# A change to a kernel

A Trainium2 kernel in Tile for eight cores. Each change is traced through the code before it is run; then its result is given, and at the end why.

## The inputs

From the reference program:

~~~python
D_MODEL = 1024
BATCH = 1
SEQ = 512
DEPTH = 1
DEC_BATCH = 1
DEC_SEQ = 1024
PAST_LEN = 128
HEAD_DIM = 64
HEADS_PER_GROUP = 8
ATTN_PATTERNS = ((128, 1), (512, 4), (2048, 16))
N_GROUPS = len(ATTN_PATTERNS)
N_ATTN_HEADS = N_GROUPS * HEADS_PER_GROUP
ATTN_WIDTH = N_ATTN_HEADS * HEAD_DIM
ATTN_OUT = HEADS_PER_GROUP * HEAD_DIM
SGU_WIDTH = D_MODEL
CHUNK = 128
SGU_GROUPS = 8
SGU_GROUP_DIM = SGU_WIDTH // SGU_GROUPS
D_FF = 4 * D_MODEL
IN_COLS = 3 * ATTN_WIDTH + 2 * SGU_WIDTH + 2 * D_MODEL
EPS = 1e-6
MASK_VALUE = -1e30
kernel_name = "gated_dilated_attn_sgu_encoder"
_drawn_inputs = setup_float32
def setup_float32(seed: int = 0) -> dict:
    key = jax.random.key(0)
    ks = jax.random.split(key, 16)
    f32 = jnp.float32
    def normal(k, shape, scale):
        return jax.random.normal(k, shape, f32) * scale
    return {
        "x_prompt": normal(ks[0], (BATCH, SEQ, D_MODEL), 1.0),
        "x_sample": normal(ks[1], (DEC_BATCH, DEC_SEQ, D_MODEL), 1.0),
        "g_mix": 1.0 + normal(ks[2], (DEPTH, D_MODEL), 0.02),
        "w_in": normal(ks[3], (DEPTH, D_MODEL, IN_COLS), D_MODEL ** -0.5),
        "w_s": normal(ks[4], (DEPTH, SGU_GROUPS, CHUNK, CHUNK), CHUNK ** -0.5),
        "b_s": 1.0 + normal(ks[5], (DEPTH, SGU_GROUPS, CHUNK), 0.02),
        "g_sgu": 1.0 + normal(ks[6], (DEPTH, SGU_WIDTH), 0.02),
        "w_branch_a": normal(ks[7], (DEPTH, ATTN_OUT, D_MODEL), ATTN_OUT ** -0.5),
        "w_branch_b": normal(ks[8], (DEPTH, SGU_WIDTH, D_MODEL), SGU_WIDTH ** -0.5),
        "w_out": normal(ks[9], (DEPTH, D_MODEL, D_MODEL), D_MODEL ** -0.5),
        "g_mlp": 1.0 + normal(ks[10], (DEPTH, D_MODEL), 0.02),
        "w_up": normal(ks[11], (DEPTH, D_MODEL, D_FF), D_MODEL ** -0.5),
        "w_down": normal(ks[12], (DEPTH, D_FF, D_MODEL), D_FF ** -0.5),
        "g_final": 1.0 + normal(ks[13], (D_MODEL,), 0.02),
    }
def setup_float32(seed=0):
    import zlib
    import numpy as np
    out = dict(_drawn_inputs(seed))
    spreads = {}
    factors = {'g_mix': 4.095, 'b_s': 29.71, 'g_sgu': 29.545, 'g_mlp': 15.338, 'g_final': 7.541}
    for name, (base, spread) in spreads.items():
        noise = np.random.default_rng([zlib.crc32(name.encode()), seed]).standard_normal(out[name].shape)
        drawn = base * np.exp(spread * noise) if base else spread * noise
        out[name] = __import__('jax').numpy.asarray(drawn.astype(out[name].dtype))
    for name, factor in factors.items():
        out[name] = (out[name] * factor).astype(out[name].dtype)
    return out
def setup_inputs():
    return {k: jnp.asarray(v).astype(jnp.bfloat16) for k, v in setup_float32(0).items()}
~~~

## The kernel

This version passes the check below. Parts that the changes do not touch are left out, as marked.

~~~python
import numpy as np
import ml_dtypes
import concourse.bass as bass
import concourse.tile as tile
from concourse import mybir
from concourse.dve_ops import TENSOR_TENSOR_REDUCE, TENSOR_TENSOR_REDUCE_ADD_MIN
from concourse.kernels.custom_comms.mesh import (
    tile_mesh_allgather_device,
    tile_mesh_alltoall_device,
)
BF = mybir.dt.bfloat16
F32 = mybir.dt.float32
# ... lines 13 to 15 left out
EPS = 1e-6
NEG = -1e30
ALL = ("core_a", "core_b", "hbm")
GRP = [list(range(8))]
AW = 1536
def input_shard_spec():
    return {
        "w_s": (None, ALL, None, None),
        "b_s": (None, ALL, None),
        "g_sgu": (None, ALL),
    }
def _tables():
    i = np.arange(128)[:, None]
    c = np.arange(256)[None, :]
    rel = np.abs(c - 64 - i)
    t256 = np.where(rel <= 64, -rel, NEG)
    q = np.arange(128)[None, :]
    d = np.abs(i - q)
    bnd = np.where(((i < 64) != (q < 64)) & (d <= 64), -d, NEG)
    g2s = np.where(i // 64 == q // 64, -d, NEG)
    g2p = np.where(i // 32 == q // 32, -d, NEG)
# ... lines 37 to 52 stand in the diff
    RB = RA + 40 * KB
    RC = RB + 53 * KB
    with tc.sbuf_pool(name="big", bufs=1) as pool, tc.psum_pool(name="ps", bufs=1) as psum:
        cur = {"r0": R0, "ra": RA, "rb": RB, "rc": RC}
        lim = {"r0": RA, "ra": RB, "rb": RC, "rc": RC + 65 * KB}
        def T(region, name, shape, dtype=BF):
            n = int(np.prod(shape[1:])) * mybir.dt.size(dtype)
            n = (n + 31) // 32 * 32
            off = cur[region]
            cur[region] += n
            assert cur[region] <= lim[region], (region, name, cur[region] - lim[region])
            return pool.tile(shape, dtype, name=name, tag=name, offset=off)
        def PS(tag, shape, dtype=F32):
# ... lines 66 to 152 stand in the diff
            s.va12 = T("rc", "va12" + name, [128, nb, 2, 128])
            s.va1b = T("rc", "va1b" + name, [128, 4, 128]) if nb == 8 else None
            s.uT = T("rc", "uT" + name, [128, n])
            s.vs = T("rc", "vs" + name, [128, nb, 128])
            s.ss = T("rc", "ss" + name, [128, nb], F32)
            s.ssg = T("r0", "ssg" + name, [128, 8, nb], F32)
            s.sg = T("rc", "sg" + name, [128, 8, 2, tok])
            s.su = T("rc", "su" + name, [128, 8, tok])
            s.sa = T("rc", "sa" + name, [64, 8, tok])
# ... lines 162 to 176 stand in the diff
        pT = [T("rc", f"pT{i}", [128, 512]) for i in range(3)]
        gt = [pf[0]]
# ... lines 179 to 206 stand in the diff
            if g == 0:
                return t[0:64, 512 * c : 512 * c + 512], None
            d = 4 if g == 1 else 16
# ... lines 210 to 216 stand in the diff
                    nc.tensor.matmul(ps[:], wt[:, k, col : col + 128], rhs(k), start=k == 0, stop=k == 7)
                return ps
            def evac(dst, g, src, eng, scale):
                out, d = order(s, g, dst, c)
                if d is not None:
                    src = src.rearrange("p (j r) -> p j r", r=d)
                if eng == "act":
                    nc.scalar.activation(out, src, ACT.Copy, scale=scale)
                else:
                    nc.vector.tensor_scalar(out, src, scale, None, ALU.mult)
            ps = mm(0)
            evac(s.q[0], 0, ps[0:64, :], "act", 0.125)
            evac(s.q[1], 1, ps[64:128, :], "dve", 0.125)
            ps = mm(128)
            evac(s.q[2], 2, ps[0:64, :], "act", 0.125)
            evac(s.k[0], 0, ps[64:128, :], "dve", 1.0)
            ps = mm(256)
            evac(s.k[1], 1, ps[0:64, :], "act", 1.0)
            evac(s.k[2], 2, ps[64:128, :], "dve", 1.0)
            ps = mm(384)
            w = 128
            nc.scalar.activation(
                res(s.vT[0:64, :], 4)[:, 128 * c : 128 * c + 128, :],
                ps[0:64, :].rearrange("p (j r) -> p j r", r=4), ACT.Copy)
            nc.vector.tensor_copy(
                res(s.vT[64:128, :], 16)[:, 32 * c : 32 * c + 32, :],
                ps[64:128, :].rearrange("p (j r) -> p j r", r=16))
# ... lines 244 to 267 stand in the diff
                nc.vector.custom_op(
                    TENSOR_TENSOR_REDUCE, out=junk[:, 0:128], in0=s.vs[:, b + j, :], in1=s.vs[:, b + j, :],
                    s0=0.0, s1=1.0, accum_out=s.ss[:, b + j : b + j + 1])
        def v_rest(s):
            nb = s.nb
            nc.vector.tensor_copy(s.va0b[0:64, :, 0:64], s.va0[64:128, 0 : nb - 1, 0:64])
            nc.vector.tensor_copy(s.va0b[64:128, :, 0:64], s.va0[0:64, 1:nb, 0:64])
            for i0 in range(0, nb, 4):
                ps = PS("at", [128, 4, 2, 64], BF)
                for i in range(4):
                    nc.tensor.transpose(ps[:, i, :, :].rearrange("p a b -> p (a b)"), s.vT[:, 128 * (i0 + i) : 128 * (i0 + i) + 128], ident[:])
                nc.vector.tensor_copy(s.va12[:, i0 : i0 + 4, :, 0:64], ps[:])
            if nb == 8:
                v = s.va12[:].rearrange("p (r h) g e -> p r h g e", h=2)
                nc.vector.tensor_copy(s.va1b[0:64, :, 0:64], v[64:128, :, 0, 0, 0:64])
                nc.vector.tensor_copy(s.va1b[64:128, :, 0:64], v[0:64, :, 1, 0, 0:64])
        def s1(s):
            nb, n = s.nb, s.n
            s.nm = T("r0", "nm" + s.name, [128, 3 * nb], F32)
            s.nmb = T("r0", "nmb" + s.name, [128, 3 * nb])
            jobs = []
            for b in range(nb):
                lo, hi = max(0, 128 * b - 64), min(n, 128 * b + 192)
                jobs.append((0, b, lo, hi, bias0[:, lo - 128 * b + 64 : hi - 128 * b + 64], b))
            for i in range(nb):
                if nb == 8:
                    r, h = i // 2, i % 2
                    lo, hi = (0, 192) if h == 0 else (64, 256)
                    off = lo - 128 * h + 64
                    jobs.append((1, i, 256 * r + lo, 256 * r + hi, bias1[:, off : off + 192], nb + i))
                else:
                    jobs.append((1, i, 128 * i, 128 * i + 128, bias1[:, 64:192], nb + i))
            for i in range(nb):
                jobs.append((2, i, 128 * i, 128 * i + 128, s.bias2[:], 2 * nb + i))
# ... lines 302 to 308 stand in the diff
                        s0=3e38, s1=-1.0, accum_out=s.nm[:, col : col + 1])
            nc.vector.tensor_copy(s.nmb[:], s.nm[:])
        def outcols(s, g, i, half):
            if g == 0:
                return [(i // 4, lambda a, i=i: a[:, 128 * (i % 4) : 128 * (i % 4) + 128], lambda p: p)]
            if g == 1:
                r, c = (i // 2, i % 2) if s.nb == 8 else (i, 0)
                return [(c, lambda a, r=r: a.rearrange("p (j r) -> p r j", r=4)[:, r, :], lambda p: p)]
            rn = 2 if s.nb == 8 else 4
            out = []
            for c in range(s.nch):
# ... lines 320 to 325 left out
        def rows(s):
            nb = s.nb
            for c in range(s.nch):
                R = []
                for g in range(3):
                    ps = PS("at", [128, 512])
                    for i in range(nb):
                        for cc, fo, fi in outcols(s, g, i, 0):
                            if cc == c:
                                col = g * nb + i
                                nc.tensor.matmul(fo(ps[:]), s.nmb[:, col : col + 1].to_broadcast([128, 128]), fi(ident[:]), start=True, stop=True)
                    R.append(ps)
                nc.scalar.activation(mrow[64:65, :], R[0][64:65, :], ACT.Copy)
                nc.vector.tensor_tensor(mrow[64:65, :], mrow[64:65, :], R[1][64:65, :], ALU.min)
                q0 = s.q[0][64:65, 512 * c : 512 * c + 512]
# ... lines 341 to 349 stand in the diff
            m0 = [(0, i, 128 * i, 128 * i, s.va0[:, i, :], outcols(s, 0, i, 0)) for i in range(nb)]
            b0 = []
            for i in range(nb - 1):
                lo = 128 * i + 64
                if i % 4 == 3:
                    oc = [(0, lambda a: a[:, 448:512], lambda p: p[:, 0:64]), (1, lambda a: a[:, 0:64], lambda p: p[:, 64:128])]
                else:
                    oc = [(i // 4, lambda a, o=128 * (i % 4) + 64: a[:, o : o + 128], lambda p: p)]
                b0.append((0, i, lo, lo, s.va0b[:, i, :], oc))
            m1 = [(1, i, 128 * i, 128 * i, s.va12[:, i, 0, :], outcols(s, 1, i, 0)) for i in range(nb)]
            b1 = []
            if nb == 8:
                for r in range(4):
                    lo = 256 * r + 64
# ... lines 364 to 367 left out
                    b1.append((1, r, lo, lo, s.va1b[:, r, :], oc))
            m2 = [(2, i, 128 * i, 128 * i, s.va12[:, i, 1, :], outcols(s, 2, i, 0)) for i in range(nb)]
            for lst, tb in ((m0, bias0[:, 64:192]), (b0, bnd0[:]), (m1, bias1[:, 64:192]), (b1, bnd1[:]), (m2, s.bias2[:])):
                for a in range(0, len(lst), 4):
                    groups.append((lst[a : a + 4], tb))
            acc = [PS("acc", [128, 512]) for _ in range(s.nch)]
            total = [0] * s.nch
            for lst, _ in groups:
                for t in lst:
                    for c, _, _ in t[5]:
                        total[c] += 1
            seen = [0] * s.nch
            for gi, (lst, tb) in enumerate(groups):
                m = len(lst)
                ps = PS("at", [128, 4, 128])
                for j, (g, i, ko, qo, va, oc) in enumerate(lst):
                    nc.tensor.matmul(ps[:, j, :], s.k[g][:, ko : ko + 128], s.q[g][:, qo : qo + 128], start=True, stop=True)
                f = pf[gi % 2]
                p = pT[gi % 3]
                nc.vector.tensor_tensor(
                    f[:, 0 : 128 * m].rearrange("p (a b) -> p a b", a=m), ps[:, 0:m, :],
                    tb.unsqueeze(1).to_broadcast([128, m, 128]), ALU.add)
                nc.scalar.activation(p[:, 0 : 128 * m], f[:, 0 : 128 * m], ACT.Exp)
                for j, (g, i, ko, qo, va, oc) in enumerate(lst):
                    pt = p[:, 128 * j : 128 * j + 128]
# ... lines 393 to 405 stand in the diff
            tile_mesh_alltoall_device(tc, dst, src, replica_groups=GRP)
        def sgu(s):
            tile_mesh_allgather_device(tc, s.ssg[:], s.ss[:], "R p f -> S p R f", replica_groups=GRP)
            rv = T("r0", "rv" + s.name, [128, s.nb], F32)
            nc.vector.tensor_reduce(rv[:], s.ssg[:].rearrange("p r n -> p n r"), AX.X, ALU.add)
            nc.gpsimd.tensor_scalar(rv[:], rv[:], 1.0 / 1024, EPS, ALU.mult, ALU.add)
            nc.gpsimd.tensor_tensor(rv[:], rv[:], mhalf[:, 0 : s.nb], ALU.pow)
            for b in range(s.nb):
                nc.vector.tensor_scalar(s.vs[:, b, :], s.vs[:, b, :], rv[:, b : b + 1], None, ALU.mult)
            for c in range(s.nch):
                ps = PS("mm", [128, 4, 128])
                for j in range(4):
                    nc.tensor.matmul(ps[:, j, :], s.vs[:, 4 * c + j, :], wsT[:], start=True, stop=True)
# ... lines 419 to 486 stand in the diff
        WD = (0, 6, 13, 20, 32)
        wd = []
        def load_wd(region, i):
            wd.append(T(region, f"wd{i}", [128, WD[i + 1] - WD[i], 1024]))
            nc.sync.dma_start(out=wd[i][:], in_=wk("w_down", 8)[:, WD[i] : WD[i + 1], :])
# ... lines 492 to 509 stand in the diff
                    c = c0 + j
                    for k in range(8):
                        nc.tensor.matmul(pb[:, j, :], wb[:, k, 128 * c : 128 * c + 128], s.ru[:, k, :], start=k == 0, stop=k == 7)
                nc.vector.tensor_tensor(t1[:].rearrange("p (a b) -> p a b", a=per), pb[:], s.rg[:, c0 : c0 + per, 1, :], ALU.mult)
                pa = PS("mm", [128, per, t])
                for j in range(per):
                    c = c0 + j
                    for k in range(4):
                        nc.tensor.matmul(pa[:, j, :], wa[:, k, 128 * c : 128 * c + 128], s.at[:, k, :], start=k == 0, stop=k == 3)
                nc.vector.tensor_tensor(t2[:].rearrange("p (a b) -> p a b", a=per), pa[:], s.rg[:, c0 : c0 + per, 0, :], ALU.mult)
                nc.vector.tensor_tensor(s.mg[:, c0 : c0 + per, :].rearrange("p a b -> p (a b)"), t1[:], t2[:], ALU.add)
# ... lines 521 to 531 stand in the diff
                    c = c0 + j
                    for k in range(8):
                        nc.tensor.matmul(po[:, j, :], wo[:, k, 128 * c : 128 * c + 128], s.mg[:, k, :], start=k == 0, stop=k == 7)
                nc.vector.tensor_tensor(s.x1[:, c0 : c0 + per, :], po[:], s.xT[:, c0 : c0 + per, :], ALU.add)
                nc.scalar.activation(sq[:, c0 : c0 + per, :], s.x1[:, c0 : c0 + per, :], ACT.Square)
            nc.vector.tensor_tensor(xg[:], s.x1[:], gT[:, 8:16].unsqueeze(2).to_broadcast([128, 8, t]), ALU.mult)
            pr = PS("mm", [128, t])
            for k in range(8):
                nc.tensor.matmul(pr[:], ones[:], sq[:, k, :], start=k == 0, stop=k == 7)
            rb = T("r0", "rb" + s.name, [128, t], F32)
            nc.scalar.activation(rb[:], pr[:], ACT.Ln, scale=1.0 / 1024, bias=epsb[:])
            nc.scalar.activation(rb[:], rb[:], ACT.Exp, scale=-0.5)
            nc.vector.tensor_tensor(s.h2[:], xg[:], rb[:].unsqueeze(1).to_broadcast([128, 8, t]), ALU.mult)
# ... lines 545 to 553 stand in the diff
                for j in range(per):
                    f = f0 + j
                    w = wu[f // 12 > 0]
                    fc = 128 * (f - (12 if f >= 12 else 0))
                    for k in range(8):
                        nc.tensor.matmul(pu[:, j, :], w[:, k, fc : fc + 128], s.h2[:, k, :], start=k == 0, stop=k == 7)
                rl = relu[n % 2]
                nc.scalar.activation(rl[:], pu[:].rearrange("p a b -> p (a b)"), ACT.Relu)
# ... lines 562 to 571 stand in the diff
                    for f in range(32):
                        nc.tensor.matmul(pd[:, j, :], wdt(f)[:, 128 * c : 128 * c + 128], s.r2[:, f, :], start=f == 0, stop=f == 31)
                xs_ = s.x1[:, c0 : c0 + per, :]
                nc.vector.tensor_tensor(xs_, pd[:], xs_, ALU.add)
                nc.scalar.activation(s.sq[:, c0 : c0 + per, :], xs_, ACT.Square)
# ... lines 577 to 605 stand in the diff
        outproj(P)
        cur["ra"] = RA
        load_wd("ra", 3)
        yrS = T("ra", "yrS", [128, 8, 1024])
        up(S)
        down(S, outs[1], yrS)
        up(P)
        cur["rb"] = RB
# ... lines 614 to 617 stand in the diff
~~~

## The check

Each version is built for the chip and then run in the instruction-level simulator with its race detector on. The run must end, and the outputs must be finite and agree with the reference within bounds. A version can fail by a data race, a semaphore race, a deadlock, NaN or inf, wrong values, a read of memory that it has not written, or a refusal by the build. The simulator fills memory that was never written with NaN and refuses most reads of bytes that still belong to an earlier tile. Tile gives a tile its slot at its first write; tiles of one tag take their slots in the order in which the code first writes them, while other ready work may be reordered; a deadlock over slots is found when the kernel is built.

## Change 1, to the kernel above

~~~diff
--- before.py
+++ after.py
@@ -37,16 +37,18 @@
     tab = np.concatenate([t256, bnd, g2s, g2p], axis=1).astype(ml_dtypes.bfloat16)
     sl = (2.0 ** (-8.0 * np.arange(1, 25) / 24)).astype(np.float32).reshape(3, 8)
     sl = sl * np.array([1, 4, 16], np.float32)[:, None]
-    slopes = np.ascontiguousarray(np.broadcast_to(sl.T[:, None, :], (8, 128, 3))).astype(np.float32)
+    first = (np.arange(8) < 4).astype(np.float32)
+    cols = np.concatenate([sl.T, first[:, None], 1 - first[:, None]], axis=1)
+    slopes = np.ascontiguousarray(np.broadcast_to(cols[:, None, :], (8, 128, 5))).astype(np.float32)
     return tab, slopes, np.eye(128, dtype=ml_dtypes.bfloat16)
 class Seq:
     pass
 def kernel(tc, ins, outs):
     nc = tc.nc
-    pid = nc.sync.partition_id()
     tab_np, slopes_np, eye_np = _tables()
     tab_d = nc.inline_tensor(tab_np, name="own_tab")
     slopes_d = nc.inline_tensor(slopes_np, name="own_slopes")
+    ones_d = nc.inline_tensor(np.ones((1, 3072), ml_dtypes.bfloat16), name="own_ones")
     eye_d = nc.inline_tensor(eye_np, name="own_eye")
     KB = 1024
     R0, RA = 0, 49 * KB
@@ -66,87 +68,115 @@
             bufs = {"mm": 3, "at": 3, "acc": 2}[tag]
             return psum.tile(shape, dtype, name="ps_" + tag, tag=tag, bufs=bufs)
         ident = T("r0", "ident", [128, 128])
+        gmn = T("r0", "gmn", [8, 128])
         nc.scalar.dma_start(out=ident[:], in_=eye_d[:, :])
+        nc.scalar.dma_start(out=gmn[:], in_=ins["g_mix"][0, :].rearrange("(k p) -> k p", p=128))
         x_s, x_p = ins["x_sample"], ins["x_prompt"]
-        xb = [T("rb", f"xb{i}", [128, 1024]) for i in range(4)]
-        xs = [T("rb", f"xs{i}", [128, 1024]) for i in range(2)]
+        wa = T("ra", "wa", [128, 4, 1024])
+        wb = T("ra", "wb", [128, 8, 1024])
+        ra_wo = cur["ra"]
+        xb = [T("ra", f"xb{i}", [128, 1024]) for i in range(4)]
+        xs = [T("ra", f"xs{i}", [128, 1024]) for i in range(2)]
+        xown = T("ra", "xown", [128, 1024])
+        xoth = T("ra", "xoth", [128, 1024])
+        xr = T("rb", "xr", [128, 1024])
+        xrp = T("rb", "xrp", [64, 1024])
         wt = T("rb", "wt", [128, 8, 1088])
-        hTS = T("rb", "hTS", [128, 8, 1024])
-        hTP = T("rb", "hTP", [128, 8, 512])
+        hT0 = T("rb", "hT0", [128, 8, 512])
+        hTo = T("rb", "hTo", [128, 8, 128])
+        hTg = T("rb", "hTg", [128, 8, 8, 128])
         w_in = ins["w_in"]
         wsrc = w_in[0, :, :].rearrange("(k p) c -> p k c", p=128)
+        for b in range(4):
+            nc.sync.dma_start(out=xb[b][:], in_=x_s[0, 128 * b : 128 * b + 128, :])
+        pid = nc.sync.partition_id()
         def load_w(dst0, width, src0):
             nc.sync.dma_start(
                 out=wt[:, :, dst0 : dst0 + width],
                 in_=wsrc[:, :, bass.ds(pid * width + src0, width)],
                 allow_slow_non_contiguous=True,
             )
-        def load_x(src, b, n):
-            nc.sync.dma_start(out=xb[n % 4][:], in_=src[0, 128 * b : 128 * b + 128, :])
-        gains = T("r0", "gains", [128, 128])
-        nc.gpsimd.memset(gains[:], 0.0)
-        for n, key in enumerate(("g_mix", "g_mlp")):
-            nc.scalar.dma_start(out=gains[8 * n : 8 * n + 8, :], in_=ins[key][0, :].rearrange("(k p) -> k p", p=128))
-        nc.scalar.dma_start(out=gains[16:24, :], in_=ins["g_final"][:].rearrange("(k p) -> k p", p=128))
-        nc.scalar.dma_start(out=gains[24:25, :], in_=ins["g_sgu"][0:1, :])
-        wsn = T("r0", "wsn", [128, 128])
-        nc.scalar.dma_start(out=wsn[:], in_=ins["w_s"][0, 0, :, :])
-        bsb = T("r0", "bsb", [128, 128])
-        nc.scalar.dma_start(out=bsb[:], in_=ins["b_s"][0, 0, :].partition_broadcast(128))
-        slopes = T("r0", "slopes", [128, 3], F32)
+        pid4 = pid % 4
+        load_w(0, 64, 0)
+        load_w(64, 64, 512)
+        slopes = T("r0", "slopes", [128, 5], F32)
         nc.sync.dma_start(out=slopes[:], in_=slopes_d[bass.ds(pid, 1), :, :].rearrange("o p g -> (o p) g"))
-        tabb = T("rc", "tabb", [128, 640])
-        nc.scalar.dma_start(out=tabb[:], in_=tab_d[:, :])
-        for b in range(4):
-            load_x(x_s, b, b)
-        for g in range(3):
-            load_w(64 * g, 64, 512 * g)
+        nc.sync.dma_start(out=xown[:], in_=x_s[0, bass.ds(pid4 * 128 + 512, 128), :])
+        nc.sync.dma_start(out=xoth[:], in_=x_p[0, bass.ds(pid4 * 128, 128), :])
+        load_w(128, 64, 1024)
         for g in range(3):
             load_w(192 + 64 * g, 64, AW + 512 * g)
         for g in (1, 2):
             load_w(384 + 64 * (g - 1), 64, 2 * AW + 512 * g)
         load_w(896, 64, 2 * AW)
+        load_w(960, 128, 3 * AW + 1024)
         load_w(512, 128, 3 * AW)
-        load_w(960, 128, 3 * AW + 1024)
         load_w(640, 128, 3 * AW + 2048)
         load_w(768, 128, 3 * AW + 3072)
+        tabb = T("rc", "tabb", [128, 640])
+        nc.sync.dma_start(out=tabb[:], in_=tab_d[:, :])
+        kt = {}
+        for nm, n in (("S", 1024), ("P", 512)):
+            kt[nm] = T("rc", "kt" + nm, [65, 3, n])
+            nc.sync.dma_start(out=kt[nm][64:65, :, :].rearrange("p g n -> p (g n)"), in_=ones_d[:, 0 : 3 * n])
+        for h in range(2):
+            nc.sync.dma_start(out=xr[64 * h : 64 * h + 64, :], in_=x_s[0, bass.ds(pid * 64 + 512 * h, 64), :])
+        nc.sync.dma_start(out=xrp[:], in_=x_p[0, bass.ds(pid * 64, 64), :])
+        gains = T("r0", "gains", [128, 128])
+        nc.gpsimd.memset(gains[:], 0.0)
+        nc.sync.dma_start(out=gains[0:8, :], in_=ins["g_mlp"][0, :].rearrange("(k p) -> k p", p=128))
+        nc.sync.dma_start(out=gains[8:16, :], in_=ins["g_final"][:].rearrange("(k p) -> k p", p=128))
+        nc.sync.dma_start(out=gains[16:17, :], in_=ins["g_sgu"][0:1, :])
+        wsn = T("r0", "wsn", [128, 128])
+        nc.sync.dma_start(out=wsn[:], in_=ins["w_s"][0, 0, :, :])
+        bsb = T("r0", "bsb", [128, 128])
+        nc.sync.dma_start(out=bsb[:], in_=ins["b_s"][0, 0, :].partition_broadcast(128))
+        wu = [T("r0", "wu0", [128, 8, 1536])]
+        wk = lambda key, k: ins[key][0, :, :].rearrange("(k p) c -> p k c", p=128)
+        nc.sync.dma_start(out=wa[:], in_=wk("w_branch_a", 4))
+        nc.sync.dma_start(out=wb[:], in_=wk("w_branch_b", 8))
+        nc.sync.dma_start(out=wu[0][:], in_=wk("w_up", 8)[:, :, 0:1536])
+        mhalf = T("r0", "mhalf", [128, 12], F32)
+        nc.gpsimd.memset(mhalf[:], -0.5)
         ones = T("r0", "ones", [128, 128])
         nc.gpsimd.memset(ones[:], 1.0)
         epsb = T("r0", "epsb", [128, 1], F32)
         nc.gpsimd.memset(epsb[:], EPS)
-        mhalf = T("r0", "mhalf", [128, 12], F32)
-        nc.gpsimd.memset(mhalf[:], -0.5)
+        tc.keep_in_program_order(nc.scalar.preload_act_table_set("gelu_and_others"))
         gT = T("r0", "gT", [128, 25], F32)
         ps = PS("at", [128, 1024], BF)
-        nc.tensor.transpose(ps[:, 0:128], gains[:], ident[:])
-        nc.vector.tensor_copy(gT[:], ps[:, 0:25])
+        nc.tensor.transpose(ps[:, 0:8], gmn[:], ident[0:8, 0:8])
+        nc.vector.tensor_copy(gT[:, 0:8], ps[:, 0:8])
         wsT = T("r0", "wsT", [128, 128])
-        ps = PS("at", [128, 1024], BF)
-        nc.tensor.transpose(ps[:, 0:128], wsn[:], ident[:])
-        nc.vector.tensor_copy(wsT[:], ps[:, 0:128])
         bias0 = T("r0", "bias0", [128, 256], F32)
         bias1 = T("r0", "bias1", [128, 256], F32)
         bnd0 = T("r0", "bnd0", [128, 128], F32)
         bnd1 = T("r0", "bnd1", [128, 128], F32)
         bias2s = T("r0", "bias2s", [128, 128], F32)
         bias2p = T("r0", "bias2p", [128, 128], F32)
-        for dst, src, g in (
-            (bias0, tabb[:, 0:256], 0),
-            (bias1, tabb[:, 0:256], 1),
-            (bnd0, tabb[:, 256:384], 0),
-            (bnd1, tabb[:, 256:384], 1),
-            (bias2s, tabb[:, 384:512], 2),
-            (bias2p, tabb[:, 512:640], 2),
-        ):
-            nc.gpsimd.tensor_scalar(dst[:], src, slopes[:, g : g + 1], None, ALU.mult)
-        def seq(name, n, hT, tok, bias2):
+        def consts():
+            ps = PS("at", [128, 1024], BF)
+            nc.tensor.transpose(ps[:, 0:128], gains[:], ident[:])
+            nc.tensor.transpose(ps[:, 128:256], wsn[:], ident[:])
+            nc.vector.tensor_copy(gT[:, 8:25], ps[:, 0:17])
+            nc.vector.tensor_copy(wsT[:], ps[:, 128:256])
+            for dst, src, g in (
+                (bias0, tabb[:, 0:256], 0),
+                (bias1, tabb[:, 0:256], 1),
+                (bnd0, tabb[:, 256:384], 0),
+                (bnd1, tabb[:, 256:384], 1),
+                (bias2s, tabb[:, 384:512], 2),
+                (bias2p, tabb[:, 512:640], 2),
+            ):
+                nc.vector.tensor_scalar(dst[:], src, slopes[:, g : g + 1], None, ALU.mult)
+        def seq(name, n, tok, bias2):
             s = Seq()
-            s.name, s.n, s.nb, s.hT, s.tok, s.bias2 = name, n, n // 128, hT, tok, bias2
+            s.name, s.n, s.nb, s.tok, s.bias2 = name, n, n // 128, tok, bias2
             nb = s.nb
             s.nch = n // 512
             s.x1, s.x0 = None, None
             s.q = [T("rc", f"q{g}{name}", [65, n]) for g in range(3)]
-            s.k = [T("rc", f"k{g}{name}", [65, n]) for g in range(3)]
+            s.k = [kt[name][:, g, :] for g in range(3)]
             s.vT = T("rc", "vT" + name, [128, n])
             s.va0 = T("rc", "va0" + name, [128, nb, 128])
             s.va0b = T("rc", "va0b" + name, [128, nb - 1, 128])
@@ -162,15 +192,18 @@
             s.rg = T("r0", "rg" + name, [128, 8, 2, tok])
             s.ru = T("r0", "ru" + name, [128, 8, tok])
             s.ra = T("r0", "ra" + name, [64, 8, tok])
-            s.xT = T("r0", "xT" + name, [128, 8, tok])
-            for g in range(3):
-                nc.gpsimd.memset(s.q[g][64:65, :], 0.0)
-                nc.gpsimd.memset(s.k[g][64:65, :], 1.0)
             for va in (s.va0[:], s.va0b[:], s.va12[:]) + ((s.va1b[:],) if nb == 8 else ()):
-                nc.gpsimd.memset(va, 1.0)
+                nc.gpsimd.memset(va[..., 64:128], 1.0)
             return s
-        S = seq("S", 1024, hTS, 128, bias2s)
-        P = seq("P", 512, hTP, 64, bias2p)
+        S = seq("S", 1024, 128, bias2s)
+        rc_s = cur["rc"]
+        P = seq("P", 512, 64, bias2p)
+        xTa = T("r0", "xTa", [128, 8, 192])
+        S.xT, P.xT = xTa[:, :, 0:128], xTa[:, :, 128:192]
+        S.rhs = lambda k, c: hT0[:, k, :] if c == 0 else hTg[:, 0:4, k, :]
+        P.rhs = lambda k, c: hTg[:, 4:8, k, :]
+        S.lhs = lambda k, b: hT0[:, k, 128 * b : 128 * b + 128] if b < 4 else hTg[:, b - 4, k, :]
+        P.lhs = lambda k, b: hTg[:, b + 4, k, :]
         rwork = cur["rc"]
         junk = T("rc", "junk", [128, 256])
         pf = [T("rc", f"pf{i}", [128, 512], F32) for i in range(2)]
@@ -179,28 +212,23 @@
         sgt = [T("rc", f"sgt{i}", [128, 512]) for i in range(1)]
         mrow = T("rc", "mrow", [65, 512], F32)
         st = [T("r0", f"st{i}", [128, 4], F32) for i in range(4)]
-        def prep(s, src, b0, nb, first):
-            acc = st[(first * 2) % 4]
-            for j in range(nb):
-                xt = xb[(first + j) % 4]
-                nc.scalar.activation(xs[(first + j) % 2][:], xt[:], ACT.Square, accum_out=acc[:, j : j + 1])
-            r = st[(first * 2 + 1) % 4]
-            nc.gpsimd.tensor_scalar(r[:, 0:nb], acc[:, 0:nb], 1.0 / 1024, EPS, ALU.mult, ALU.add)
-            nc.gpsimd.tensor_tensor(r[:, 0:nb], r[:, 0:nb], mhalf[:, 0:nb], ALU.pow)
-            for j in range(nb):
-                xt = xb[(first + j) % 4]
-                sc = xs[(first + j) % 2]
-                nc.vector.tensor_scalar(sc[:], xt[:], r[:, j : j + 1], None, ALU.mult)
-                ps = PS("at", [128, 8, 128], BF)
+        def prep(n, xt, dst):
+            acc, r = st[n % 4][:, 0:1], st[n % 4][:, 1:2]
+            sc = xs[n % 2]
+            nc.scalar.activation(sc[:], xt[:], ACT.Square, accum_out=acc)
+            nc.gpsimd.tensor_scalar(r, acc, 1.0 / 1024, EPS, ALU.mult, ALU.add)
+            nc.gpsimd.tensor_tensor(r, r, mhalf[:, 0:1], ALU.pow)
+            nc.vector.tensor_scalar(sc[:], xt[:], r, None, ALU.mult)
+            ps = PS("at", [128, 8, 128], BF)
+            for k in range(8):
+                nc.tensor.transpose(ps[:, k, :], sc[:, 128 * k : 128 * k + 128], ident[:])
+            nc.vector.tensor_tensor(dst, ps[:], gT[:, 0:8].unsqueeze(2).to_broadcast([128, 8, 128]), ALU.mult)
+        def residual():
+            for src, n, o in ((xr, 128, 0), (xrp, 64, 128)):
+                ps = PS("at", [128, 8, n], BF)
                 for k in range(8):
-                    nc.tensor.transpose(ps[:, k, :], sc[:, 128 * k : 128 * k + 128], ident[:])
-                b = b0 + j
-                nc.vector.tensor_tensor(
-                    s.hT[:, :, 128 * b : 128 * b + 128],
-                    ps[:],
-                    gT[:, 0:8].unsqueeze(2).to_broadcast([128, 8, 128]),
-                    ALU.mult,
-                )
+                    nc.tensor.transpose(ps[:, k, :], src[:, 128 * k : 128 * k + 128], ident[0:n, 0:n])
+                nc.vector.tensor_copy(xTa[:, :, o : o + n], ps[:])
         def res(ap, d):
             return ap.rearrange("p (r j) -> p j r", r=d)
         def order(s, g, t, c):
@@ -210,7 +238,7 @@
             w = 512 // d
             return res(t[0:64, :], d)[:, w * c : w * c + w, :], d
         def proj_T(s, c):
-            rhs = lambda k: s.hT[:, k, 512 * c : 512 * c + 512]
+            rhs = lambda k: s.rhs(k, c)
             def mm(col):
                 ps = PS("mm", [128, 512])
                 for k in range(8):
@@ -244,24 +272,23 @@
         def proj_u(s, c):
             ps = PS("mm", [128, 512])
             for k in range(8):
-                nc.tensor.matmul(ps[:], wt[:, k, 512:640], s.hT[:, k, 512 * c : 512 * c + 512], start=k == 0, stop=k == 7)
+                nc.tensor.matmul(ps[:], wt[:, k, 512:640], s.rhs(k, c), start=k == 0, stop=k == 7)
             nc.scalar.activation(s.uT[:, 512 * c : 512 * c + 512], ps[:], ACT.Gelu)
         def proj_gates(s, c):
-            m = 512 // s.tok
             for gi in range(2):
                 ps = PS("mm", [128, 512])
                 for k in range(8):
                     col = 640 + 128 * gi
-                    nc.tensor.matmul(ps[:], wt[:, k, col : col + 128], s.hT[:, k, 512 * c : 512 * c + 512], start=k == 0, stop=k == 7)
+                    nc.tensor.matmul(ps[:], wt[:, k, col : col + 128], s.rhs(k, c), start=k == 0, stop=k == 7)
                 nc.scalar.activation(gt[0][:], ps[:], ACT.Tanh, scale=0.5)
                 nc.vector.tensor_scalar(
-                    s.sg[:, m * c : m * c + m, gi, :],
-                    gt[0][:].rearrange("p (s t) -> p s t", s=m), 0.5, 0.5, ALU.mult, ALU.add)
+                    s.sg[:, :, gi, 64 * c : 64 * c + 64],
+                    gt[0][:].rearrange("p (s t) -> p s t", s=8), 0.5, 0.5, ALU.mult, ALU.add)
         def proj_nat(s, b):
             ps = PS("mm", [128, 2, 192])
             for j in range(2):
                 for k in range(8):
-                    nc.tensor.matmul(ps[:, j, :], s.hT[:, k, 128 * (b + j) : 128 * (b + j) + 128], wt[:, k, 896:1088], start=k == 0, stop=k == 7)
+                    nc.tensor.matmul(ps[:, j, :], s.lhs(k, b + j), wt[:, k, 896:1088], start=k == 0, stop=k == 7)
             nc.vector.tensor_copy(s.va0[:, b : b + 2, 0:64], ps[:, :, 0:64])
             nc.scalar.activation(s.vs[:, b : b + 2, :], ps[:, :, 64:192], ACT.Gelu)
             for j in range(2):
@@ -302,7 +329,7 @@
             for a in range(0, len(jobs), 2):
                 ps = PS("at", [128, 2, 256])
                 for j, (g, i, lo, hi, tb, col) in enumerate(jobs[a : a + 2]):
-                    nc.tensor.matmul(ps[:, j, 0 : hi - lo], s.q[g][:, 128 * i : 128 * i + 128], s.k[g][:, lo:hi], start=True, stop=True)
+                    nc.tensor.matmul(ps[:, j, 0 : hi - lo], s.q[g][0:64, 128 * i : 128 * i + 128], s.k[g][0:64, lo:hi], start=True, stop=True)
                 for j, (g, i, lo, hi, tb, col) in enumerate(jobs[a : a + 2]):
                     nc.vector.custom_op(
                         TENSOR_TENSOR_REDUCE_ADD_MIN, out=junk[:, 0 : hi - lo], in0=ps[:, j, 0 : hi - lo], in1=tb,
@@ -341,9 +368,12 @@
                 nc.vector.tensor_tensor(q0, mrow[64:65, :], R[2][64:65, :], ALU.min)
                 for g, d in ((1, 4), (2, 16)):
                     w = 512 // d
-                    nc.gpsimd.tensor_copy(
-                        res(s.q[g][64:65, :], d)[:, w * c : w * c + w, :],
-                        q0.rearrange("p (j r) -> p j r", r=d))
+                    dst = res(s.q[g][64:65, :], d)[:, w * c : w * c + w, :]
+                    src = q0.rearrange("p (j r) -> p j r", r=d)
+                    if g == 1:
+                        nc.vector.tensor_copy(dst, src)
+                    else:
+                        nc.scalar.activation(dst, src, ACT.Copy)
         def s2(s):
             nb, n = s.nb, s.n
             groups = []
@@ -393,13 +423,13 @@
                     for c, fo, fi in oc:
                         nc.tensor.matmul(fo(acc[c][:]), va, fi(pt), start=seen[c] == 0, stop=seen[c] == total[c] - 1, skip_group_check=True)
                         seen[c] += 1
-            m = 512 // s.tok
             for c in range(s.nch):
                 rl = pf[c % 2]
                 nc.scalar.activation(rl[0:64, :], acc[c][64:128, :], ACT.Ln)
                 nc.scalar.activation(rl[0:64, :], rl[0:64, :], ACT.Exp, scale=-1.0)
                 nc.vector.tensor_tensor(
-                    s.sa[:, m * c : m * c + m, :].rearrange("p a b -> p (a b)"), acc[c][0:64, :], rl[0:64, :], ALU.mult)
+                    s.sa[:, :, 64 * c : 64 * c + 64], acc[c][0:64, :].rearrange("p (a b) -> p a b", a=8),
+                    rl[0:64, :].rearrange("p (a b) -> p a b", a=8), ALU.mult)
         def flat(t):
             return t[:].rearrange("p s g t -> p s (g t)")
         def a2a(dst, src):
@@ -419,68 +449,52 @@
                 nc.vector.scalar_tensor_tensor(
                     sgt[0][:].rearrange("p (a b) -> p a b", a=4), ps[:], gT[:, 24:25],
                     bsb[:].unsqueeze(1).to_broadcast([128, 4, 128]), ALU.mult, ALU.add)
-                m = 512 // s.tok
                 nc.vector.tensor_tensor(
-                    s.su[:, m * c : m * c + m, :].rearrange("p a b -> p (a b)"), sgt[0][:], s.uT[:, 512 * c : 512 * c + 512], ALU.mult)
+                    s.su[:, :, 64 * c : 64 * c + 64], sgt[0][:].rearrange("p (a b) -> p a b", a=8),
+                    s.uT[:, 512 * c : 512 * c + 512].rearrange("p (a b) -> p a b", a=8), ALU.mult)
             a2a(s.ru[:], s.su[:])
-        def own_x(s, src):
-            xo = xb[0 if s.nb == 8 else 1][0 : s.tok, :]
-            nc.sync.dma_start(out=xo, in_=src[0, bass.ds(pid * s.tok, s.tok), :])
-            ps = PS("at", [128, 8, s.tok], BF)
-            for k in range(8):
-                nc.tensor.transpose(ps[:, k, :], xo[:, 128 * k : 128 * k + 128], ident[0 : s.tok, 0 : s.tok])
-            nc.vector.tensor_copy(s.xT[:], ps[:])
-        prep(S, x_s, 0, 2, 0)
-        prep(S, x_s, 2, 2, 2)
-        load_x(x_s, 4, 4)
-        load_x(x_s, 5, 5)
-        load_x(x_s, 6, 6)
-        load_x(x_s, 7, 7)
+        for b in range(4):
+            prep(b, xb[b], hT0[:, :, 128 * b : 128 * b + 128])
+        nc.scalar.activation(xown[:], xown[:], ACT.Copy, scale=slopes[:, 3:4])
+        nc.vector.scalar_tensor_tensor(xown[:], xoth[:], slopes[:, 4:5], xown[:], ALU.mult, ALU.add)
+        prep(4, xown, hTo[:])
+        tile_mesh_allgather_device(
+            tc, hTg[:].rearrange("p r k t -> p r (k t)"), hTo[:].rearrange("p k t -> p (k t)"), "R p f -> S p R f", replica_groups=GRP)
         proj_T(S, 0)
         proj_nat(S, 0)
         proj_nat(S, 2)
-        proj_u(S, 0)
-        proj_gates(S, 0)
-        prep(S, x_s, 4, 2, 4)
-        prep(S, x_s, 6, 2, 6)
-        for b in range(4):
-            load_x(x_p, b, 8 + b)
+        consts()
         proj_T(S, 1)
+        v_rest(S)
+        s1(S)
         proj_nat(S, 4)
         proj_nat(S, 6)
+        proj_u(S, 0)
         proj_u(S, 1)
+        proj_gates(S, 0)
         proj_gates(S, 1)
-        wa = T("ra", "wa", [128, 4, 1024])
-        wb = T("ra", "wb", [128, 8, 1024])
+        residual()
+        cur["ra"] = ra_wo
         wo = T("ra", "wo", [128, 8, 1024])
-        wu = [T("r0", "wu0", [128, 8, 1536])]
-        wk = lambda key, k: ins[key][0, :, :].rearrange("(k p) c -> p k c", p=128)
-        nc.sync.dma_start(out=wa[:], in_=wk("w_branch_a", 4))
-        nc.sync.dma_start(out=wb[:], in_=wk("w_branch_b", 8))
         nc.sync.dma_start(out=wo[:], in_=wk("w_out", 8))
-        nc.sync.dma_start(out=wu[0][:], in_=wk("w_up", 8)[:, :, 0:1536])
+        rows(S)
+        tc.keep_in_program_order(nc.scalar.preload_act_table_set("natural_log_exp_and_others"))
+        s2(S)
+        a2a(S.ra[:], S.sa[:])
         a2a(flat(S.rg), flat(S.sg))
-        v_rest(S)
-        s1(S)
-        rows(S)
-        s2(S)
+        proj_T(P, 0)
         sgu(S)
-        a2a(S.ra[:], S.sa[:])
-        prep(P, x_p, 0, 4, 8)
-        proj_T(P, 0)
         proj_nat(P, 0)
         proj_nat(P, 2)
         proj_u(P, 0)
         proj_gates(P, 0)
-        a2a(flat(P.rg), flat(P.sg))
         v_rest(P)
         s1(P)
         rows(P)
         s2(P)
+        a2a(P.ra[:], P.sa[:])
+        a2a(flat(P.rg), flat(P.sg))
         sgu(P)
-        a2a(P.ra[:], P.sa[:])
-        own_x(S, x_s)
-        own_x(P, x_p)
         cur["rb"] = RB
         wu.append(T("rb", "wu1", [128, 8, 2560]))
         nc.sync.dma_start(out=wu[1][:], in_=wk("w_up", 8)[:, :, 1536:4096])
@@ -492,18 +506,30 @@
         def wdt(f):
             i = max(j for j in range(4) if WD[j] <= f)
             return wd[i][:, f - WD[i], :]
+        cur["rc"] = RC
+        t1 = T("rc", "t1", [128, 512])
+        t2 = T("rc", "t2", [128, 512])
+        relu = [T("rc", f"relu{i}", [128, 512]) for i in range(2)]
+        for s in (S, P):
+            t = s.tok
+            s.at = T("rc", "at" + s.name, [128, 4, t])
+            s.mg = T("rc", "mg" + s.name, [128, 8, t])
+            s.x1 = T("rc", "x1" + s.name, [128, 8, t], F32)
+            s.sq = T("rc", "sq" + s.name, [128, 8, t])
+            s.xg = T("rc", "xg" + s.name, [128, 8, t])
+            s.h2 = T("rc", "h2" + s.name, [128, 8, t])
+        S.r2 = T("rc", "r2", [128, 32, 128])[:]
+        ysS = T("rc", "ysS", [128, 1024])
+        assert cur["rc"] <= rc_s, (cur["rc"], rc_s)
         load_wd("rb", 0)
-        cur["rc"] = RC
         load_wd("rc", 1)
         load_wd("rc", 2)
         def branch(s):
             t = s.tok
             per = 512 // t
-            s.at = T("rc", "at" + s.name, [128, 4, t])
             ra = s.ra[:].rearrange("p (a two) f -> p a two f", two=2)
             nc.vector.tensor_copy(s.at[0:64, :, :], ra[:, :, 0, :])
             nc.vector.tensor_copy(s.at[64:128, :, :], ra[:, :, 1, :])
-            s.mg = T("rc", "mg" + s.name, [128, 8, t])
             for c0 in range(0, 8, per):
                 pb = PS("mm", [128, per, t])
                 for j in range(per):
@@ -521,11 +547,7 @@
         def outproj(s):
             t = s.tok
             per = 512 // t
-            s.x1 = T("rc", "x1" + s.name, [128, 8, t], F32)
-            sq = T("rc", "sq" + s.name, [128, 8, t])
-            s.sq = sq
-            xg = T("rc", "xg" + s.name, [128, 8, t])
-            s.h2 = T("rc", "h2" + s.name, [128, 8, t])
+            sq, xg = s.sq, s.xg
             for c0 in range(0, 8, per):
                 po = PS("mm", [128, per, t])
                 for j in range(per):
@@ -545,9 +567,7 @@
         def up(s):
             t = s.tok
             per = 512 // t
-            if t == 128:
-                s.r2 = T("rc", "r2", [128, 32, t])[:]
-            else:
+            if t == 64:
                 s.r2 = S.r2[:, 0:16, :].rearrange("p a (b t) -> p (a b) t", t=t)
             for n, f0 in enumerate(range(0, 32, per)):
                 pu = PS("mm", [128, per, t])
@@ -562,10 +582,10 @@
                 nc.vector.tensor_tensor(s.r2[:, f0 : f0 + per, :].rearrange("p a b -> p (a b)"), rl[:], rl[:], ALU.mult)
         def down(s, out, yr):
             t = s.tok
-            per = 512 // t
             pss = PS("acc", [t, 1])
             x2g = s.mg
-            for c0 in range(0, 8, per):
+            for c0, c1 in ((0, 4), (4, 8)) if t == 128 else ((0, 4), (4, 7), (7, 8)):
+                per = c1 - c0
                 pd = PS("mm", [128, per, t])
                 for j in range(per):
                     c = c0 + j
@@ -577,29 +597,28 @@
                 nc.vector.tensor_tensor(x2g[:, c0 : c0 + per, :], xs_, gT[:, 16 + c0 : 16 + c0 + per].unsqueeze(2).to_broadcast([128, per, t]), ALU.mult)
             for k in range(8):
                 nc.tensor.matmul(pss[:], s.sq[:, k, :], ones[:, 0:1], start=k == 0, stop=k == 7)
-            py = PS("at", [t, 8, 128], BF)
+            py = [PS("at", [t, 4, 128], BF) for _ in range(2)]
             for k in range(8):
-                nc.tensor.transpose(py[:, k, :], x2g[:, k, :], ident[:])
+                nc.tensor.transpose(py[k // 4][:, k % 4, :], x2g[:, k, :], ident[:])
             ry = T("r0", "ry" + s.name, [t, 1], F32)
             nc.vector.tensor_scalar(ry[:], pss[:], 1.0 / 1024, EPS, ALU.mult, ALU.add)
             nc.gpsimd.tensor_tensor(ry[:], ry[:], mhalf[0:t, 0:1], ALU.pow)
             if t == 128:
-                ys = T("rc", "ys" + s.name, [128, 1024])
-                nc.vector.tensor_scalar(ys[:, 0:512], py[:, 0:4, :].rearrange("p a b -> p (a b)"), ry[:], None, ALU.mult)
-                nc.scalar.activation(ys[:, 512:1024], py[:, 4:8, :].rearrange("p a b -> p (a b)"), ACT.Copy, scale=ry[:])
+                ys = ysS
+                nc.vector.tensor_scalar(ys[:, 0:512], py[0][:].rearrange("p a b -> p (a b)"), ry[:], None, ALU.mult)
+                nc.scalar.activation(ys[:, 512:1024], py[1][:].rearrange("p a b -> p (a b)"), ACT.Copy, scale=ry[:])
                 tile_mesh_allgather_device(tc, yr[:], ys[:], "R p f -> S p R f", replica_groups=GRP)
-                nc.sync.dma_start(out=out[0, :, :].rearrange("(r p) d -> p r d", p=128), in_=yr[:])
+                for h in range(2):
+                    nc.sync.dma_start(
+                        out=out[0, 512 * h : 512 * h + 512, :].rearrange("(r p) d -> p r d", p=64), in_=yr[64 * h : 64 * h + 64, :, :])
             else:
                 ys = t1
-                nc.vector.tensor_scalar(ys[0:64, :], py[:, 0:4, :].rearrange("p a b -> p (a b)"), ry[:], None, ALU.mult)
-                nc.scalar.activation(ys[64:128, :], py[:, 4:8, :].rearrange("p a b -> p (a b)"), ACT.Copy, scale=ry[:])
+                nc.vector.tensor_scalar(ys[0:64, :], py[0][:].rearrange("p a b -> p (a b)"), ry[:], None, ALU.mult)
+                nc.scalar.activation(ys[64:128, :], py[1][:].rearrange("p a b -> p (a b)"), ACT.Copy, scale=ry[:])
                 tile_mesh_allgather_device(tc, yr[:], ys[:], "R p f -> S p R f", replica_groups=GRP)
                 for h in range(2):
                     nc.sync.dma_start(
                         out=out[0, :, 512 * h : 512 * h + 512].rearrange("(r p) d -> p r d", p=64), in_=yr[64 * h : 64 * h + 64, :, :])
-        t1 = T("rc", "t1", [128, 512])
-        t2 = T("rc", "t2", [128, 512])
-        relu = [T("rc", f"relu{i}", [128, 512]) for i in range(2)]
         branch(S)
         outproj(S)
         branch(P)
@@ -614,4 +633,4 @@
         yrP = T("rb", "yrP", [128, 8, 512])
         down(P, outs[0], yrP)
         import sys
-        print({k: (cur[k] , lim[k]) for k in cur}, file=sys.stderr)
+        print({k: (cur[k] , lim[k]) for k in cur}, rc_s, file=sys.stderr)
~~~

### Trace

1. The diff, in order.
   - `_tables`: `slopes` grows from 3 to 5 columns. A `[1, 3072]` ones table is added.
   - Head of kernel: `xb`, `xs`, `xown`, `xoth`, `wa`, `wb` go to region ra. `xr`, `xrp`, `wt`, `hT0`, `hTo`, `hTg` go to rb. DMAs are reordered and `pid4` is new. `kt` replaces the k tiles, with row 64 loaded by DMA. `consts()` now holds two transposes and the bias tables.
   - `seq`: the memsets of `q` row 64 and `k` row 64 go. The `va` memset narrows to `va[..., 64:128]`. `xTa` and the `rhs`/`lhs` lambdas are new.
   - `prep` works on one block at a time; `residual` is new.
   - Projections read `s.rhs` and `s.lhs`. `sg`, `su`, `sa` take a 64-column chunk layout.
   - `s1` contracts rows 0:64 only. `rows` copies `q` row 64 on VectorE and ScalarE.
   - Main sequence: an allgather of `hTo`, and new positions for `v_rest(S)`, `s1(S)`, the `a2a` calls and `sgu`.
   - Tail: tiles are allocated at `cur["rc"] = RC`, `py` is split in two, the output DMA is split in two.

2. Space, ra: `wa` 8192 + `wb` 16384 = 24576. `xb` 8192, `xs` 4096, `xown` 2048 and `xoth` 2048 bring 40960, exactly 40 KiB, and the assert uses `<=`. `wo` restarts at `ra_wo` (24576) and adds 16384, 40960 again. It fits without a spare byte.

3. Space, r0: the constants up to `wsT`, `wu0` (24576) included, come to 26624. Bias tables 4096 give 30720. S adds 8448 and P 4224, giving 43392. `xTa` 3072, `st` 128, `nm`/`nmb` 256, `rv` 64, `rb` 768 and `ry` 64 end at 47744 of 50176.

4. Space, rb: 2048 + 2048 + 17408 + 8192 + 2048 + 16384 = 48128 of 54272. Later `wu1` 40960 + `wd0` 12288 = 53248. Both fit.

5. Space, rc: `tabb` 1280 + `kt` 9216 + S 29472 = 39968, which is `rc_s`. P's 14112 gives 54080, and the work tiles 10752 give 64832 of 66560. The tail list is t1, t2, relu 4096; S 13312; P 6656; `r2` 8192; `ysS` 2048: 34304, below `rc_s`, so the new assert holds. `wd1` and `wd2` (14336 each) end at 62976.

6. Does the gather deliver the right blocks? `slopes[:, 3:4]` is 1 for cores 0 to 3 and `slopes[:, 4:5]` is 1 for cores 4 to 7. Core 0 keeps `x_s` rows 512:640, core 3 rows 896:1024, core 4 `x_p` rows 0:128, core 7 rows 384:512. So `hTg[:, r]` holds S block 4 + r for r < 4 and P block r − 4 after that. `S.lhs` uses `b - 4` and `P.lhs` uses `b + 4`, which agrees. The highest read, 384 + 512 + 128 = 1024, stays inside `x_s`.

7. Who writes row 64 of `q` before `s2` reads it? The zero fill is gone, but `s1` now reads `s.q[g][0:64, ...]` and `s.k[g][0:64, ...]`. `rows(S)` precedes `s2(S)`. It writes `q[0]` row 64 in chunks 0:512 and 512:1024, and `q[1]`, `q[2]` through `res(...)[:, w * c : w * c + w, :]`, w = 128 and 32, over both chunks. All 1024 columns are covered. `k` row 64 comes from `ones_d[:, 0 : 3 * n]`, 3072 elements for S. This suspicion fails.

8. The narrowed memset puts a new burden on columns 0:64 of each `va` tile. Their writers are:
   - `va0`: `nc.vector.tensor_copy(s.va0[:, b : b + 2, 0:64], ps[:, :, 0:64])` in `proj_nat`, two blocks per call.
   - `va0b`, `va12`, `va1b`: `v_rest`.

   For S, `v_rest` reads `s.va0[64:128, 0 : nb - 1, 0:64]`, blocks 0 to 6, and `s.va0[0:64, 1:nb, 0:64]`, blocks 1 to 7, with nb = 8.

9. Which `va0` blocks exist at that point? The new sequence is `proj_T(S, 0)`, `proj_nat(S, 0)`, `proj_nat(S, 2)`, `consts()`, `proj_T(S, 1)`, `v_rest(S)`, `s1(S)`, `proj_nat(S, 4)`, `proj_nat(S, 6)`. The call with b = 0 writes blocks 0 and 1; the call with b = 2 writes 2 and 3. `v_rest(S)` comes next. Blocks 4 to 7 are written only by the two calls behind it. The old sequence ran all four `proj_nat` calls before `v_rest(S)`.

10. Could dependency tracking move the later writes in front? Dependencies follow the order in which code issues accesses. The `v_rest` copy is an earlier reader and `proj_nat(S, 4)` a later writer of the same bytes, so the write must wait for the read (WAR). No reordering of other ready work repairs that.

11. What do the bytes hold? The remaining fill is `nc.gpsimd.memset(va[..., 64:128], 1.0)`, whose columns exclude 0:64. `va0S` starts in the first use of rc, behind `tabb`, `kt`, `q` and `vT`; no earlier tile occupied those bytes. Columns 0:64 of blocks 4 to 7 have therefore never been written. The first copy reads blocks 4, 5, 6 on partitions 64:128, the second 4 to 7 on partitions 0:64. The old full memset would have left ones there; now it is unwritten memory, NaN in the simulator.

12. The same question for `vT`: `v_rest` transposes all eight blocks and `proj_T(S, 1)` has run. Its `res` writes over both chunks cover `vT`, so `va12` and `va1b` are whole. For P, `proj_nat(P, 0)` and `proj_nat(P, 2)` precede `v_rest(P)`. The fault is confined to `va0` of S, and its copies would reach `s2(S)` through `va0b`.

13. Remaining places. In chunk c, token 64·a + b lands in slot a at column 64·c + b, so core p owns rows 64p and 512 + 64p. `xr` loads these two halves and the split output store with `p=64` matches. `py` as two `[t, 4, 128]` tiles fits three "at" slots. The extra-dimension moving operand `hTg[:, 0:4, k, :]` carries 512 columns, within one bank; its acceptance by the builder is not settled by printed lines. `pid % 4` and the table preload are likewise not settled there.

14. Weighing: the read of `va0` blocks 4 to 7 happens on every schedule and every core, ahead of any effect on the attention result. A build refusal is only possible. The forecast is a read of memory never written, at the first two copies of `v_rest(S)`; a report of the resulting NaN is the nearest alternative.

Verdict before the run: it reads memory that it has not written, or goes out of bounds (chance of passing: 3 in 100).

### Result

The version read memory that it had not written, or went out of bounds.

~~~text
concourse.bass_interp.WorkerFailure: Worker process crashed during simulation: 1 (exit code 1), 2 (exit code 1), 3 (exit code 1), 4 (exit code 1), 5 (exit code 1), 6 (exit code 1), 7 (exit code 1), 8 (exit code 1)
Worker 1 raised RuntimeError: Attempt to read data for sbuf tensor va0S_187 (id: 47) accessed memory that's partially uninitialized
(The other workers' errors are in this exception's `raised`, and on stderr.)
~~~

## Trying a fix

Steps 9 to 11 found this fault: worker 1's `va0S_187` is the `va0` tile of S, whose blocks 4 to 7 `v_rest(S)` reads too early. The call must follow `proj_nat(S, 6)`; `s1(S)` reads no V tile and keeps its early place.

~~~diff
--- before.py
+++ after.py
@@ -466,8 +466,8 @@
         consts()
         proj_T(S, 1)
-        v_rest(S)
         s1(S)
         proj_nat(S, 4)
         proj_nat(S, 6)
+        v_rest(S)
         proj_u(S, 0)
         proj_u(S, 1)
~~~

All four `proj_nat` calls for S now precede both `va0` copies, and `v_rest(S)` still precedes `s2(S)`. No tile or offset is added; only the order of the "at" tiles of `s1` and `v_rest` swaps, each released after its evacuation. The run that failed had already been built, so the gathered operands were accepted. What remains is a second fault later on, in the reused ra and rc bytes or in the collectives. A pass is likely. Chance of passing: 80 in 100.

The patched version passed the check.

The pass confirms that the order of the calls was the fault: nothing else changed. It says nothing of a chip, where the patched version was not run. The patch cures the fault and keeps the early `s1(S)`. It gives up the early place of the `vT` transposes in `v_rest(S)`, which need only `proj_T`. Moving just the two `va0b` copies behind `proj_nat(S, 6)` would have kept that place.

## Why change 1 failed

The deciding rule rests on the code's order: Tile makes a later write wait for an earlier read of the same bytes, so no schedule moves the producers forward.

In the starting kernel all four `proj_nat` calls preceded `v_rest(S)`, and its full memset filled the tile besides.

A chip would be harmed (not run). By the code, columns 0:64 of `va0b` blocks 3 to 6 would take leftover bytes in whole or in part, never be rewritten, and enter the sums in `s2(S)`.

The trace in hindsight. The forecast was right. Steps 8 to 11 decided it, and they hold. The byte sums in steps 2 to 5 recount to 40960, 47744, 48128 and 64832.

Step 13 left `hTg[:, 0:4, k, :]`, `pid % 4` and the table preload open. The failing version built and ran to the bad read, and the patched version passes with all three, so the build and the simulator accept them. The assumption in step 6 that gathered block r comes from core r is borne out by that pass too.

To carry over. When a change moves a consumer ahead of some of its producer calls, or narrows the initial fill, list which blocks each call has written by that point and compare them with the full range that the consumer reads.
